# A change to a kernel

A Trainium2 kernel in Tile. Each change is traced through the code before it is run; then its result is given, and at the end why.

## The inputs

From the reference program:

~~~python
D_MODEL = 1024
BATCH = 1
SEQ = 256
DEPTH = 2
GRID_W = 64
CTX_LEN = 256
HEAD_DIM = 64
NA_HEADS = 8
NA_WIN_R = 8
NA_WIN_C = 16
NA_QBLK_C = 16
NA_KBAND_C = 32
FN_GROUPS = 8
FN_GROUP_DIM = 64
WA_HEADS = 8
WA_KV_HEADS = 2
WA_WINDOW = 128
WA_BLOCK = 128
D_FF = 2816
N_BRANCH = 3
N_MOD = 9
ROPE_BASE = 10000.0
EPS = 1e-6
NEG_INF = -1e30
NA_W = NA_HEADS * HEAD_DIM
FN_W = FN_GROUPS * FN_GROUP_DIM
WA_QW = WA_HEADS * HEAD_DIM
WA_KVW = WA_KV_HEADS * HEAD_DIM
BRANCH_W = NA_W
O_NA_K = NA_W
O_NA_V = 2 * NA_W
O_FN = 3 * NA_W
O_WA_Q = O_FN + FN_W
O_WA_K = O_WA_Q + WA_QW
O_WA_V = O_WA_K + WA_KVW
O_GATE = O_WA_V + WA_KVW
P_IN = O_GATE + N_BRANCH * D_MODEL
kernel_name = "hybrid_natten_fnet_swa_prefix_dit"
_drawn_inputs = setup_inputs
def setup_inputs(seed: int = 0) -> dict:
    key = jax.random.key(seed)
    ks = jax.random.split(key, 19)
    D = D_MODEL
    def nrm(k, shape, scale):
        return jax.random.normal(k, shape, jnp.float32) * scale
    return {
        "x": nrm(ks[0], (BATCH, SEQ, D), 1.0),
        "c": nrm(ks[1], (BATCH, D), 1.0),
        "ctx": nrm(ks[2], (BATCH, CTX_LEN, D), 1.0),
        "c_ctx": nrm(ks[3], (D,), 1.0),
        "w_ada": nrm(ks[4], (DEPTH, D, N_MOD * D), D ** -0.5),
        "b_ada": nrm(ks[5], (DEPTH, N_MOD * D), 0.02),
        "g_ffn1": 1.0 + nrm(ks[6], (DEPTH, D), 0.02),
        "ffn1_w13": nrm(ks[7], (DEPTH, D, 2 * D_FF), D ** -0.5),
        "ffn1_w2": nrm(ks[8], (DEPTH, D_FF, D), D_FF ** -0.5),
        "g_mix": 1.0 + nrm(ks[9], (DEPTH, D), 0.02),
        "w_in": nrm(ks[10], (DEPTH, D, P_IN), D ** -0.5),
        "na_bias": nrm(ks[11], (DEPTH, NA_HEADS, 2 * NA_WIN_R - 1, 2 * NA_WIN_C - 1), 0.1),
        "wa_sink": nrm(ks[12], (DEPTH, WA_HEADS), 1.0),
        "w_br": nrm(ks[13], (DEPTH, N_BRANCH, BRANCH_W, D), BRANCH_W ** -0.5),
        "w_out": nrm(ks[14], (DEPTH, D, D), D ** -0.5),
        "g_ffn2": 1.0 + nrm(ks[15], (DEPTH, D), 0.02),
        "ffn2_w13": nrm(ks[16], (DEPTH, D, 2 * D_FF), D ** -0.5),
        "ffn2_w2": nrm(ks[17], (DEPTH, D_FF, D), D_FF ** -0.5),
        "g_final": 1.0 + nrm(ks[18], (D,), 0.02),
    }
def setup_inputs(seed=0):
    import zlib
    import numpy as np
    out = dict(_drawn_inputs(seed))
    spreads = {}
    factors = {'g_ffn1': 4.955,
     'g_mix': 5.431,
     'na_bias': 8.0,
     'wa_sink': 8.0,
     'g_ffn2': 5.591,
     'g_final': 2.904}
    for name, (base, spread) in spreads.items():
        noise = np.random.default_rng([zlib.crc32(name.encode()), seed]).standard_normal(out[name].shape)
        drawn = base * np.exp(spread * noise) if base else spread * noise
        out[name] = jnp.asarray(drawn.astype(out[name].dtype))
    for name, factor in factors.items():
        out[name] = (out[name] * factor).astype(out[name].dtype)
    return out
~~~

## The kernel

This version passes the check below. Parts that the changes do not touch are left out, as marked.

~~~python
from contextlib import ExitStack
import numpy as np
import concourse.bass as bass
from concourse import mybir
F32 = mybir.dt.float32
F32R = mybir.dt.float32r
AF = mybir.ActivationFunctionType
ALU = mybir.AluOpType
PSUM = bass.MemoryType.PSUM
D = 1024
KD = D // 128
DEPTH = 2
NLAT = 256
NCTX = 256
NT = NLAT + NCTX
DFF = 2816
KH = DFF // 2 // 128
HD = 64
GRID_W = 64
ROWS = NLAT // GRID_W
WIN_R = 8
WIN_C = 16
WINDOW = 128
O_NA_Q, O_NA_K, O_NA_V, O_FN, O_WA_Q, O_WA_K, O_WA_V, O_GATE = (
    0, 512, 1024, 1536, 2048, 2560, 2688, 2816)
EPS = 1e-6
NEG = -1e30
SUB = 8
N_SUB = 424
N_ACT = 60
TAIL = 3
FOLD = (1, 2, 3)
EARLY_GATES = 6, 12
DUES = [[0.76, 0.237, 2.231, 2.747, 2.824, 1.036, 0.573, 0.572, 1, 7.458],
        [0.8, 0.9, 1.044, 1.349, 1.9, 0.994, 0.21, 0.494, 2, 5.963]]
class Weights:
    def __init__(self, nc, src, raw_p, w_p):
        self.nc, self.src, self.raw_p, self.w_p = nc, src, raw_p, w_p
        self.order, self.pos = [], 0
        self.loaded = self.n_hi = self.n_lo = 0
        self.raw, self.hi, self.lo = {}, {}, {}
        self.on_tile = None
        self.lo_engine = nc.vector
        self.ahead = 1
    def load_to(self, n):
        while self.loaded < min(n, N_SUB):
            t = self.raw_p.tile([128, SUB * 128], F32, tag="raw", name="raw")
            self.nc.sync.dma_start(out=t, in_=self.src[self.loaded])
            self.raw[self.loaded] = t
            self.loaded += 1
    def hi_to(self, n):
        while self.n_hi < min(n, N_SUB):
            i = self.n_hi
            self.load_to(i + 1)
            wh = self.w_p.tile([128, SUB * 128], F32R, tag="w", name="wh")
            self.nc.scalar.activation(out=wh, in_=self.raw[i], func=AF.Copy)
            self.hi[i] = wh
            self.n_hi += 1
    def lo_to(self, n):
        while self.n_lo < min(n, N_SUB):
            i = self.n_lo
            self.hi_to(i + 1)
            wl = self.w_p.tile([128, SUB * 128], F32R, tag="w", name="wl")
            self.lo_engine.tensor_tensor(out=wl, in0=self.raw.pop(i), in1=self.hi[i].bitcast(F32), op=ALU.subtract)
            self.lo[i] = wl
            self.n_lo += 1
    def align(self, n):
        while self.pos % n:
            self.next(None)
    def next(self, key, width=1):
        n, o = divmod(self.pos, SUB)
        assert o + width <= SUB
        if o == 0:
            self.hi.pop(n - 1, None)
            self.lo.pop(n - 1, None)
            self.lo_to(n + 1)
            self.hi_to(n + 1 + self.ahead)
            self.load_to(self.n_lo + 5)
        elif o == SUB // 2:
            self.lo_to(n + 1 + self.ahead)
        if self.on_tile and o % self.tile_step == 2:
            self.on_tile()
        self.order.append((key, width))
        self.pos += width
        s = slice(o * 128, (o + width) * 128)
        return self.hi[n][:, s], self.lo[n][:, s]
class Background:
    def __init__(self, em):
        self.em = em
        self.steps, self.at = [], 0
        self.done = {(0, 0), (0, 1)}
        self.loads, self.tiles, self.n_loaded = [], {}, 0
        for l in range(DEPTH):
            for g in range(9):
                if (l, g) in self.done:
                    continue
                nv = 2 if (l == 0 or g < 5) else 1
                for j in range(KD):
                    self.loads.append((l, g, j))
                    for v in range(nv):
                        self.steps.append((self._sum, (l, g, j, v, len(self.loads) - 1)))
                self.steps.append((self._fin, (l, g, nv)))
    def load_to(self, n):
        em = self.em
        while self.n_loaded < min(n, len(self.loads)):
            t = em.raw_p.tile([128, D], F32, tag="ada", name="ada", bufs=2)
            em.nc.sync.dma_start(out=t, in_=em.d["w_ada"][self.loads[self.n_loaded]])
            self.tiles[self.n_loaded] = t
            self.n_loaded += 1
    def _sum(self, l, g, j, v, i):
        self.load_to(i + 1)
        self.em.ada_sum(self.tiles[i], l, g, j, v)
        if self.steps[self.at][0] != self._sum or self.steps[self.at][1][4] != i:
            self.tiles.pop(i)
            self.load_to(i + 3)
        return True
    def _fin(self, l, g, nv):
        self.em.ada_finish(l, g, slice(0, nv), slice(0, KD))
        self.done.add((l, g))
    def step(self, n):
        while n > 0 and self.at < len(self.steps):
            f, a = self.steps[self.at]
            self.at += 1
            if f(*a):
                n -= 1
    def need(self, l, g):
        while (l, g) not in self.done:
            self.step(1)
class Norm:
    def __init__(self, em, l, g, n, ready=None):
        self.em, self.l, self.g, self.n, self.ready = em, l, g, n, ready
        self.r, self.sums, self.u, self.hn = {}, {}, {}, {}
        self.work, self.at, self.late = {}, 0, lambda: None
        vs = range(n // 256)
        self.order = [(v, k) for v in vs for k in range(KD)]
    def stage1(self, *vs):
        em, nc = self.em, self.em.nc
        ps = em.ps()
        n = 2 * len(vs)
        for i in range(n):
            s = slice(vs[0] * 256 + i * 128, vs[0] * 256 + (i + 1) * 128)
            nc.tensor.matmul(ps[:, i:i + 1], lhsT=em.ssq[:, s], rhs=em.mean, start=True, stop=em.sq7 is None)
            if em.sq7 is not None:
                nc.tensor.matmul(ps[:, i:i + 1], lhsT=em.sq7[:, s], rhs=em.mean, start=False, stop=True)
        t, r = em.small(), em.small()
        nc.vector.tensor_scalar(out=t[:, :n], in0=ps[:, :n], scalar1=EPS, scalar2=None, op0=ALU.add)
        nc.vector.reciprocal(out=r[:, :n], in_=t[:, :n])
        s = em.small()
        nc.scalar.activation(out=s[:, :n], in_=r[:, :n], func=AF.Sqrt)
        for i, v in enumerate(vs):
            self.sums[v] = s[:, 2 * i:2 * i + 2]
    def stage2(self, *vs):
        em = self.em
        ps = em.ps()
        for i, v in enumerate(vs):
            for j in range(2):
                c = slice(i * 256 + j * 128, i * 256 + (j + 1) * 128)
                em.nc.tensor.matmul(ps[:, c], lhsT=self.sums[v][:, j:j + 1].to_broadcast([128, 128]),
                                    rhs=em.ident, start=True, stop=True)
            self.r[v] = ps[:, i * 256:(i + 1) * 256]
    def _step(self, t):
        em, nc = self.em, self.em.nc
        sh, sc = em.mod[self.l, 3 * self.g], em.mod[self.l, 3 * self.g + 1]
        if t < len(self.order):
            v, k = self.order[t]
            s = slice(v * 256, (v + 1) * 256)
            if v == 0:
                self.u[k] = (em.act(), em.act())
            hs = em.tmp()[:, :256]
            nc.vector.scalar_tensor_tensor(out=hs, in0=self.r[v], scalar=sc[:, v, k:k + 1], in1=em.h[k][:, s],
                                           op0=ALU.mult, op1=ALU.mult)
            nc.scalar.activation(out=self.u[k][0][:, s], in_=hs, func=AF.Identity, bias=sh[:, v, k:k + 1])
            self.work[t] = hs
        if 0 <= t - 1 < len(self.order):
            v, k = self.order[t - 1]
            s = slice(v * 256, (v + 1) * 256)
            hi, lo = self.u[k]
            nc.vector.scalar_tensor_tensor(out=lo[:, s], in0=self.work.pop(t - 1), scalar=sh[:, v, k:k + 1],
                                           in1=hi[:, s].bitcast(F32), op0=ALU.add, op1=ALU.subtract)
    def _first(self, k):
        em, nc = self.em, self.em.nc
        hn, u32 = em.tmp(), em.tmp()
        nc.gpsimd.tensor_tensor(out=hn, in0=em.h[k], in1=self.first_r, op=ALU.mult)
        sh, sc = em.mod[self.l, 3 * self.g], em.mod[self.l, 3 * self.g + 1]
        hi, lo = self.u[k] = em.act(), em.act()
        for out in (hi, u32):
            for v in range(2):
                s = slice(v * 256, (v + 1) * 256)
                nc.scalar.activation(out=out[:, s], in_=hn[:, s], func=AF.Identity,
                                     scale=sc[:, v, k:k + 1], bias=sh[:, v, k:k + 1])
        self.late = lambda: (nc.vector if k % 2 else nc.gpsimd).tensor_tensor(
            out=lo, in0=u32, in1=hi.bitcast(F32), op=ALU.subtract)
    def chunks(self, k):
        if self.ready:
            while self.at < min(k + 2, KD):
                late = self.late
                self._first(self.at)
                late()
                self.at += 1
# ... lines 200 to 214 left out
    def all(self):
        return [self.u[k] for k in range(KD)]
class Emit:
    def __init__(self, ctx, tc, d):
        self.tc, self.nc, self.d = tc, tc.nc, d
        pool = lambda name, bufs, **k: ctx.enter_context(tc.tile_pool(name=name, bufs=bufs, **k))
        self.const = pool("const", 1)
        self.act_p = pool("act", N_ACT)
        self.raw_p = pool("raw", 5)
        self.w_p = pool("w", 8)
        self.mod_p = pool("mod", 2)
        self.sm_p = pool("sm", 4)
        self.ps_p = pool("ps", 8, space=PSUM)
        self.W = Weights(self.nc, d["ws"], self.raw_p, self.w_p)
        self.mod = {}
    def ps(self):
        return self.ps_p.tile([128, 512], F32, tag="ps", name="ps")
    def act(self):
        return self.act_p.tile([128, NT], F32R, tag="act", name="act")
    def tmp(self):
        return self.act_p.tile([128, NT], F32, tag="act", name="tmp")
    def small(self, n=4):
        return self.sm_p.tile([128, n], F32, tag="sm", name="sm", bufs=16)
    def mm3(self, ps, w, x, start, stop):
        mm = self.nc.tensor.matmul
        mm(ps, lhsT=w[0], rhs=x[0], start=start, stop=False)
        mm(ps, lhsT=w[0], rhs=x[1], start=False, stop=False)
        mm(ps, lhsT=w[1], rhs=x[0], start=False, stop=stop)
    def split(self, src, dst, scale=None):
        nc = self.nc
        hi, lo = dst
        if scale is None:
            nc.scalar.activation(out=hi, in_=src, func=AF.Copy)
            nc.vector.tensor_tensor(out=lo, in0=src, in1=hi.bitcast(F32), op=ALU.subtract)
        else:
            nc.scalar.activation(out=hi, in_=src, func=AF.Copy, scale=scale)
            nc.vector.scalar_tensor_tensor(out=lo, in0=src, scalar=scale, in1=hi.bitcast(F32),
                                           op0=ALU.mult, op1=ALU.subtract)
    def ada_sum(self, w, l, g, j, v, half=None):
        if (l, g) not in self.mod:
            self.mod[l, g] = self.mod_p.tile([128, 2, KD], F32, tag=f"mod{g}", name=f"mod{g}")
        m = self.mod[l, g][:, v, j:j + 1]
        ks = slice(0, D) if half is None else slice(half * 512, half * 512 + 512)
        self.nc.vector.tensor_tensor_reduce(out=self.dump[:, ks], in0=w, in1=self.silu_row[:, v, ks], scale=1.0,
                                            scalar=m if half else 0.0, op0=ALU.mult, op1=ALU.add, accum_out=m)
    def ada_finish(self, l, g, vs, js, src=None):
        nc = self.nc
        m = self.mod[l, g][:, vs, js]
        b = self.b_ada[:, l, g, js][:, None, :].to_broadcast(list(m.shape))
        nc.vector.tensor_tensor(out=m, in0=m if src is None else src, in1=b, op=ALU.add)
        if g in (1, 4, 7):
            gain = self.gains[:, l, g // 3, js][:, None, :].to_broadcast(list(m.shape))
            nc.vector.scalar_tensor_tensor(out=m, in0=m, scalar=1.0, in1=gain, op0=ALU.add, op1=ALU.mult)
        elif g in (2, 8):
            nc.vector.tensor_scalar(out=m, in0=m, scalar1=0.5, scalar2=None, op0=ALU.mult)
    def first_loads(self, half):
        self.first_w["scale", half] = [self.tmp() for _ in range(KD)]
        for i, t in enumerate(self.first_w["scale", half]):
            self.nc.sync.dma_start(out=t, in_=self.d["w_ada_sc"][half, i])
        yield
        for k in range(half * 4, half * 4 + 4):
            self.first_w[k] = [self.tmp() for _ in range(2)]
            for i, t in enumerate(self.first_w[k]):
                self.nc.sync.dma_start(out=t, in_=self.d["w_ada"][0, 0, k, :, i * 512:i * 512 + 512])
            if k % 2:
                self.W.load_to(min(3, k // 2 + 1))
    def first_scale(self, half):
        nc = self.nc
        ps, row, pt = self.ps(), self.tmp(), self.ps()
        for i, w in enumerate(self.first_w.pop(("scale", half))):
            nc.tensor.matmul(ps[:2, :], lhsT=self.silu_c[:, i, :], rhs=w, start=i == 0, stop=i == KD - 1)
            if i % 2:
                yield
        nc.scalar.activation(out=row[:2, :], in_=ps[:2, :], func=AF.Copy)
        for j in range(4):
            nc.tensor.matmul(pt[:, 2 * j:2 * j + 2], lhsT=row[:2, j * 128:j * 128 + 128], rhs=self.ident[:2, :2],
                             start=True, stop=True)
        if half == 0:
            self.mod[0, 1] = self.mod_p.tile([128, 2, KD], F32, tag="mod1", name="mod1")
        self.ada_finish(0, 1, slice(0, 2), slice(half * 4, half * 4 + 4),
                        pt[:, :8].rearrange("p (j v) -> p v j", v=2))
    def first_shift(self, k):
        for half, w in enumerate(self.first_w.pop(k)):
            for v in range(2):
                self.ada_sum(w, 0, 0, k, v, half)
        self.ada_finish(0, 0, slice(0, 2), slice(k, k + 1))
    def setup(self):
        nc, d = self.nc, self.d
        c = self.const
        cin = c.tile([128, KD, 2], F32, name="cin")
        nc.sync.dma_start(out=cin, in_=d["c"])
        self.silu_c = c.tile([128, KD, 2], F32, name="silu_c")
        nc.scalar.activation(out=self.silu_c, in_=cin, func=AF.Silu)
        self.ident = c.tile([128, 128], F32, name="ident")
# ... lines 309 to 312 left out
        self.b_ada = c.tile([128, DEPTH, 9, KD], F32, name="b_ada")
        nc.sync.dma_start(out=self.b_ada, in_=d["b_ada"])
        self.gains = c.tile([128, DEPTH, 3, KD], F32, name="gains")
# ... lines 316 to 319 left out
        self.h = [c.tile([128, NT], F32, name=f"h{k}") for k in range(KD)]
# ... lines 321 to 326 left out
        self.silu_row = c.tile([128, 2, D], F32, name="silu_row")
        self.dump = c.tile([128, D], mybir.dt.bfloat16, name="dump")
        self.bg = Background(self)
        self.mean = c.tile([128, 1], F32, name="mean")
        nc.vector.memset(self.mean, 1.0 / D)
        ones = c.tile([1, 128], F32, name="ones")
        nc.vector.memset(ones, 1.0)
        self.W.lo_engine = nc.gpsimd
        for i, t in enumerate(rows):
            ps = self.ps()
# ... lines 337 to 354 left out
        self.g_fin = c.tile([128, KD], F32, name="g_fin")
        self.cos = c.tile([128, NLAT], F32, name="cos")
        self.sin = c.tile([128, NLAT], F32, name="sin")
        self.masks = c.tile([128, 11, NLAT], F32, name="masks")
        nc.gpsimd.memset(self.masks[:, 10, :], 0.0)
        self.sink = c.tile([128, DEPTH, 4, 4], F32, name="sink")
        self.nsink = c.tile([128, DEPTH, 4, 4], F32, name="nsink")
        return norm
    def setup_mix(self):
        nc, d = self.nc, self.d
        nc.sync.dma_start(out=self.g_fin, in_=d["g_final"])
        nc.sync.dma_start(out=self.cos, in_=d["cos"])
        nc.sync.dma_start(out=self.sin, in_=d["sin"])
        nc.sync.dma_start(out=self.masks[:, 8:10, :], in_=d["wa_mask"])
        nc.sync.dma_start(out=self.sink, in_=d["sink"].partition_broadcast(128))
        yield
        nc.gpsimd.tensor_scalar(out=self.nsink, in0=self.sink, scalar1=-1.0, scalar2=None, op0=ALU.mult)
    def mix_loads(self, l):
        self.raw_dft = [self.tmp() for _ in range(2)]
        self.nc.sync.dma_start(out=self.raw_dft[0], in_=self.d["dft_n"])
        self.nc.sync.dma_start(out=self.raw_dft[1][:, :256], in_=self.d["dft_d"])
        self.na_bias_load(l, 0)
        self.na_bias_load(l, 1)
    def stat(self, j, lo, hi, first=False):
# ... lines 379 to 391 left out
        else:
            if self.sq7 is None:
                self.sq7 = self.tmp()
            nc.scalar.activation(out=self.sq7[:, lo:hi], in_=h, func=AF.Square)
    def add_to_h(self, ps, l, g, j, v):
        h = self.h[j][:, v * 256:(v + 1) * 256]
        self.nc.vector.scalar_tensor_tensor(out=h, in0=ps, scalar=self.mod[l, g][:, v, j:j + 1], in1=h,
                                            op0=ALU.mult, op1=ALU.add)
    def project_out(self, tiles, x, l, gate, n, nxt):
        kx = len(x)
        def group(j, lo, hi):
            ps = self.ps()
            for k in range(kx):
                w = self.W.next(tiles(j, k))
                self.mm3(ps[:, :hi - lo], w, (x[k][0][:, lo:hi], x[k][1][:, lo:hi]), k == 0, k == kx - 1)
            for v in range(lo // 256, hi // 256):
                self.add_to_h(ps[:, v * 256 - lo:(v + 1) * 256 - lo], l, gate, j, v)
            if nxt is not None:
                self.stat(j, lo, hi)
        tail = TAIL if nxt is not None and n == NT else 0
        for j in range(KD - tail):
            group(j, 0, n)
        for j in range(KD - tail, KD):
            group(j, 0, NLAT)
        if nxt is None:
            return
        if not tail:
# ... lines 419 to 427 left out
    def ffn(self, l, which, n, norm, nxt):
# ... lines 429 to 431 left out
        def swish(pa, pb):
            s = self.tmp()
            nc.scalar.activation(out=s[:, :n], in_=pa[:, :n], func=AF.Silu)
            nc.vector.tensor_tensor(out=s[:, :n], in0=s[:, :n], in1=pb[:, :n], op=ALU.mult)
            gh, gl = self.act(), self.act()
            self.split(s[:, :n], (gh[:, :n], gl[:, :n]))
            return gh, gl
        def first(passes):
            pss = [self.ps() for _ in range(4)]
            W.lo_engine = nc.gpsimd if norm.ready else nc.vector
            for vs in passes:
                lo, hi = 256 * vs[0], 256 * (vs[-1] + 1)
                for k in range(KD):
# ... lines 445 to 456 left out
                    for q in range(4):
                        w = W.next((w13, l, k * 128, (q % 2) * DFF + (q // 2) * 128))
                        self.mm3(pss[q][:, lo:hi], w, x, k == 0, k == KD - 1)
            W.lo_engine = nc.vector
            W.ahead = 2
            return [swish(pss[0], pss[1]), swish(pss[2], pss[3])]
        for half in range(2):
            g = []
            if half == 0:
                g = first([(0, 1)] if norm.ready else [(0,), (1,)] if n == NT else [(0,)])
                u = norm.all()
                ux = [(a[:, :n], b[:, :n]) for a, b in u]
            self.W.on_tile = lambda: self.bg.step(1)
            self.W.tile_step = 4 if l == 0 else 8
            for i in range(half * KH + len(g), (half + 1) * KH):
# ... lines 472 to 488 left out
    def project_rows(self, l, u, col, lo, hi, before=None):
# ... lines 490 to 492 left out
        for k in range(KD):
# ... lines 494 to 496 left out
            for t, ps in enumerate(pss):
                s = slice(lo + t * 128, lo + (t + 1) * 128)
                mm(ps, lhsT=u[k][0][:, s], rhs=w[0], start=k == 0, stop=False)
                mm(ps, lhsT=u[k][0][:, s], rhs=w[1], start=False, stop=False)
                mm(ps, lhsT=u[k][1][:, s], rhs=w[0], start=False, stop=k == KD - 1)
        return pss
    def split_heads(self, ps):
        out = []
        for a in range(2):
            t = self.act()
            t4 = t.rearrange("p (h s d) -> p h s d", s=2, d=HD)
            src = ps[:, a * 256:(a + 1) * 256].rearrange("p (h d) -> p h d", d=HD)
            self.split(src, (t4[:, :, 0, :], t4[:, :, 1, :]))
            out.append(t)
        return out
    def fourier(self, l, norm, n):
        nc, d = self.nc, self.d
        raw = self.raw_dft
        def lat(k):
            norm.chunks(k)
            if k == 2:
                norm.stage1(1)
            elif k == 4:
                norm.stage2(1)
        def pairs(pss):
            out = []
            for ps in pss:
                t = (self.act(), self.act())
                self.split(ps, t)
                out.append(t)
            return out
        def folded(pss):
            t, a, b = self.tmp(), self.tmp(), self.tmp()
            nc.scalar.activation(out=t, in_=pss[1], func=AF.Copy)
            nc.vector.tensor_tensor(out=a, in0=pss[0], in1=t, op=ALU.add)
            nc.vector.tensor_tensor(out=b, in0=pss[0], in1=t, op=ALU.subtract)
            return a, b
        x = self.project_rows(l, norm.u, O_FN, 0, NLAT, lat)
        norm.chunks(KD + 1)
        parts, x = x, []
        def ctx(k):
            norm.chunks(KD + k)
            if k == 5:
                x.append(folded(parts))
        if n > NLAT:
            parts = self.project_rows(l, norm.u, O_FN, NLAT, n, ctx)
        else:
            norm.chunks(2 * KD)
        yield
        x.append(folded(parts))
        self.W.lo_engine = nc.vector
        yield
        x = [pairs(t) for t in x]
        yield
        dft, = pairs(raw[:1])
        bd = (self.act(), self.act())
        self.split(raw[1][:, :256], (bd[0][:, :256], bd[1][:, :256]))
        yield
        ys, out = [], []
        def along_tokens(fc):
            fs = slice(fc * 128, (fc + 1) * 128)
            pss = []
            for s in range(n // 256):
                ps = self.ps()
                for i, t in enumerate(x[s]):
                    c = slice(i * 256, (i + 1) * 256)
                    self.mm3(ps[:, c], (t[0][:, fs], t[1][:, fs]), (dft[0][:, c], dft[1][:, c]), True, True)
                pss.append(ps)
# ... lines 565 to 571 left out
        def along_channels(fc):
            ps = self.ps()
            for s, y in enumerate(ys[fc]):
                for i in range(2):
                    b, c = slice(i * 128, (i + 1) * 128), slice(i * 256, (i + 1) * 256)
                    self.mm3(ps[:, s * 256:(s + 1) * 256], (bd[0][:, b], bd[1][:, b]),
                             (y[0][:, c], y[1][:, c]), i == 0, i == 1)
            ys[fc] = None
            f = self.act()[:, :n], self.act()[:, :n]
            self.split(ps[:, :n].rearrange("p (s e k) -> p s e k", e=2, k=128),
                       [a.rearrange("p (s k e) -> p s e k", e=2, k=128) for a in f])
            out.append(f)
# ... lines 584 to 588 left out
        along_channels(3)
        yield out
    def na_bias_load(self, l, p):
        self.nc.sync.dma_start(out=self.masks[:, p % 2 * 4:p % 2 * 4 + 4, :], in_=self.d["na_bias"][l, p])
    def attention(self, makers, fill):
        nc = self.nc
        blocks = []
        def scores(b, i):
            nk, k0 = len(b["kc"]) * 128, b["kc"][0] * 128
            hp, qt = divmod(i, 2)
            qs = slice(b["q0"] + qt * 128, b["q0"] + qt * 128 + 128)
            ps = self.ps()
            q, k, k_lo = b["q"][hp], b["k"][hp], b["k"][2 + hp]
            nc.tensor.matmul(ps[:, :nk], lhsT=q[:, qs], rhs=k[:, k0:k0 + nk], start=True, stop=False)
            nc.tensor.matmul(ps[:, :nk], lhsT=q[:, qs], rhs=k_lo[:, k0:k0 + nk], start=False, stop=True)
            return ps[:, :nk]
        def weights(b, i, ps):
# ... lines 606 to 612 left out
            nc.scalar.activation(out=e[:, :nk], in_=e[:, :nk], func=AF.Exp, scale=-1.0, bias=nm,
                                 accum_out=b["sum"][:, i:i + 1])
            if b["sink"] is not None:
                nc.scalar.activation(out=b["es"][:, i:i + 1], in_=b["sink"][:, i:i + 1], func=AF.Exp, bias=nm)
            b["p"].append(e)
        def normalise(b, i0, i1):
            nk = len(b["kc"]) * 128
            r, s = b["r"][:, i0:i1], b["sum"][:, i0:i1]
            if b["sink"] is not None:
                nc.vector.tensor_tensor(out=s, in0=s, in1=b["es"][:, i0:i1], op=ALU.add)
                yield
            nc.vector.reciprocal(out=r, in_=s)
            yield
            for i in range(i0, i1):
                e = b["p"][i][:, :nk]
                nc.vector.tensor_scalar(out=e, in0=e, scalar1=b["r"][:, i:i + 1], scalar2=None, op0=ALU.mult)
        def transposes(b, c):
            ps = self.ps()
            for i in range(4):
                nc.tensor.transpose(ps[:, i * 128:(i + 1) * 128], b["p"][i][:, c * 128:(c + 1) * 128], self.ident)
            t = (self.act(), self.act())
            nc.scalar.activation(out=t[0], in_=ps, func=AF.Copy)
            b["pt"][c] = (t, ps)
        def small_part(b, c):
            t, ps = b["pt"][c]
            nc.vector.tensor_tensor(out=t[1], in0=ps, in1=t[0].bitcast(F32), op=ALU.subtract)
        def values(b, c):
            n = len(b["kc"])
            if c == 0:
                b["ps"] = self.ps(), self.ps()
            t, _ = b["pt"].pop(c)
            for hp in range(2):
                cs = slice(hp * 256, hp * 256 + 256)
                v = b["v"](b["kc"][c], hp)
                for j in range(2):
                    nc.tensor.matmul(b["ps"][hp][:, :256], lhsT=v, rhs=t[j][:, cs],
                                     start=c == 0 and j == 0, stop=c == n - 1 and j == 1)
            if c == n - 1:
                b["t"] = self.tmp()
                for hp in range(2):
                    for j in range(2):
                        nc.scalar.activation(out=b["t"][hp * 64:hp * 64 + 64, j * 256:j * 256 + 256],
                                             in_=b["ps"][hp][j * 64:j * 64 + 64, :256], func=AF.Copy)
        def gather(b):
            add = nc.vector if b is blocks[-1] else nc.gpsimd
            t = b.pop("t")
            add.tensor_tensor(out=b["o"][:, b["q0"]:b["q0"] + 256], in0=t[:, :256], in1=t[:, 256:], op=ALU.add)
            b["left"]()
        def at(g, first, n):
            i, c = divmod(g - first, 4)
            if 0 <= i < len(makers):
                if n is None:
                    n = len(blocks[i]["kc"])
                if c < n:
                    return blocks[i], c
            return None
        for g in range(4 * len(makers) + 8):
            if g % 4 == 0 and g // 4 < len(makers):
                b = makers[g // 4]()
                for name in ("nm", "sum", "es", "r"):
                    b[name] = self.small()
                b["p"], b["pt"] = [], {}
                blocks.append(b)
            x = at(g, 0, 4)
            ps = scores(*x) if x else None
            norms = []
            for i in range(2):
                y = at(g, 3 + 2 * i, 1)
                if y:
                    norms.append(normalise(y[0], 2 * i, 2 * i + 2))
            def more():
                for y in norms:
                    next(y, None)
            more()
            y = at(g, 7, None)
            if y:
                small_part(*y)
            more()
            y = at(g, 6, None)
            if y:
                transposes(*y)
            for i in range(max(0, g // 4 - 4), len(blocks)):
                b = blocks[i]
                if g == 4 * i + 8 + len(b["kc"]) - 1 and "t" in b:
                    gather(b)
            more()
            if x:
                weights(*x, ps)
                if g % 4 == 3 and x[0]["after"]:
                    x[0]["after"]()
            y = at(g, 7, None)
            if y:
                values(*y)
            fill((g + 1) / 4)
        for b in blocks:
            if "t" in b:
                gather(b)
    def mix(self, l, norm, nxt):
        nc, W = self.nc, self.W
        ctxq = l < DEPTH - 1
        n = NT if ctxq else NLAT
        per = n // 256
        fourier = self.fourier(l, norm, n)
        next(fourier)
        u = norm.all()
        if l == 0:
            next(self.mix_setup, None)
        v_na = [self.split_heads(ps) for ps in self.project_rows(
            l, u, O_NA_V, 0, NT, lambda k: next(fourier) if k in FOLD else None)]
        res, pending, later, items, spare, clock = {}, [], [], [], [], [0]
        def project(name, cols, n, evac):
            ps = self.ps()
            for k in range(KD):
                w = W.next(("w_in", l, k * 128, cols))
                self.mm3(ps[:, :n], w, (u[k][0][:, :n], u[k][1][:, :n]), k == 0, k == KD - 1)
                if k == KD - 1:
                    pending.append([evac(name, ps, n), 0])
                yield
        def stack(name, hi, lo, n):
            a, b = self.act(), self.act()
            x, y = slice(0, 64), slice(64, 128)
            if "q" in name[0]:
                moves = (a, x, hi, x), (a, y, lo, x), (b, x, lo, y), (b, y, hi, y)
                res[name] = a, b
            else:
                c, d = self.act(), self.act()
                moves = ((a, x, hi, x), (a, y, hi, x), (b, x, hi, y), (b, y, hi, y),
                         (c, x, lo, x), (c, y, lo, x), (d, x, lo, y), (d, y, lo, y))
                res[name] = a, b, c, d
            for t, i, s, j in moves:
                nc.sync.dma_start(out=t[i, :n].bitcast(F32), in_=s[j, :n].bitcast(F32))
        def plain(scale):
            def evac(name, ps, n):
                hi, lo = self.act(), self.act()
                nc.scalar.activation(out=hi[:, :n], in_=ps[:, :n], func=AF.Copy, scale=scale)
                yield
                nc.vector.scalar_tensor_tensor(out=lo[:, :n], in0=ps[:, :n], scalar=scale,
                                               in1=hi[:, :n].bitcast(F32), op0=ALU.mult, op1=ALU.subtract)
                stack(name, hi, lo, n)
            return evac
        def rope(scale):
            def evac(name, ps, n):
                t, r = self.tmp()[:, :n], self.tmp()[:, :NLAT]
                nc.scalar.activation(out=t, in_=ps[:, :n], func=AF.Copy)
                for b in range(4):
                    o = 32 * (b ^ 1)
                    nc.sync.dma_start(out=r[32 * b:32 * b + 32], in_=t[o:o + 32, :NLAT])
                yield 2
                for x, y, z, op in ((t, t, self.cos, ALU.mult), (r, r, self.sin, ALU.mult), (t, t, r, ALU.add)):
                    nc.gpsimd.tensor_tensor(out=x[:, :NLAT], in0=y[:, :NLAT], in1=z, op=op)
                yield 1
                hi, lo = self.act(), self.act()
                nc.scalar.activation(out=hi[:, :n], in_=t, func=AF.Copy, scale=scale)
                yield
                nc.vector.scalar_tensor_tensor(out=lo[:, :n], in0=t, scalar=scale, in1=hi[:, :n].bitcast(F32),
                                               op0=ALU.mult, op1=ALU.subtract)
                stack(name, hi, lo, n)
            return evac
        def raw(name, ps, n):
            if not spare:
                t = self.tmp()
                spare.extend(t[:, i:i + n] for i in range(0, NT, n))
            t = spare.pop()
            nc.scalar.activation(out=t, in_=ps[:, :n], func=AF.Copy)
            res[name] = t
            yield
        def turn(name, ps, n):
            t = self.tmp()
            nc.scalar.activation(out=t, in_=ps, func=AF.Copy)
            yield
            pt = self.ps()
            for i in range(4):
                nc.tensor.transpose(pt[:, i * 128:(i + 1) * 128], t[:, i * 128:(i + 1) * 128], self.ident)
            yield
            res[name] = self.split_heads(pt)
        def push(due, name, cols, n, evac):
            items.append((due, project(name, cols, n, evac)))
        P = DUES[l]
        for p in range(4):
            due = max(0.0, P[0] * p - P[1])
            push(due, ("nk", p), O_NA_K + 128 * p, NT, plain(1.0))
            push(due, ("nq", p), O_NA_Q + 128 * p, n, plain(0.125))
        push(P[2], "wv", O_WA_V, NT, turn)
        push(P[3], ("wk", 0), O_WA_K, NT, rope(1.0))
        for p in range(4):
            push(P[4] + P[5] * p, ("wq", p), (O_WA_Q + p * 64, O_WA_Q + (p + 4) * 64), n, rope(0.125))
            if p:
                push(P[4] + P[5] * p + P[6], ("gate", p - 1), O_GATE + (p - 1) * D, n, raw)
        n_early = EARLY_GATES[l]
        for i in range(3, n_early):
            push(P[9] + P[7] * (i - 3), ("gate", i), O_GATE + i % 3 * D + i // 3 * 128, n, raw)
        total, points = 0, [(0.0, 0)]
        for due, _ in items:
            total += KD
            if points[-1][0] == due:
                points[-1] = (due, total)
            else:
                points.append((due, total))
        done = [0]
        def pieces(n, force=False):
            for _ in range(n):
                for job in pending + later:
                    if job[1] <= clock[0] or force:
                        break
                else:
                    return
                wait = next(job[0], "end")
                if wait == "end":
                    (pending if job in pending else later).remove(job)
                else:
                    job[1] = clock[0] + (wait or 0)
        def fill(t, n=P[8]):
            k, t = total, t / per
            for (t0, s0), (t1, s1) in zip(points, points[1:]):
                if t <= t1:
                    k = round(s0 + (s1 - s0) * (t - t0) / (t1 - t0))
                    break
            if t <= 0:
                k = points[0][1]
            clock[0] += 1
            pieces(n)
            while done[0] < k:
                if next(items[0][1], 0) == 0:
                    items.pop(0)
                else:
                    done[0] += 1
        def ready(name):
            while name not in res:
                pieces(1, True)
            return res[name]
        o_na, o_wa = [], []
        def split_out(o, p):
            hi, lo = self.act()[:, :n], self.act()[:, :n]
            nc.scalar.activation(out=hi, in_=o[p][:, :n], func=AF.Copy)
            yield
            nc.vector.tensor_tensor(out=lo, in0=o[p][:, :n], in1=hi.bitcast(F32), op=ALU.subtract)
            o[p] = hi, lo
        def left(o, p, lat):
            if o is o_na and (not lat or not ctxq):
                return lambda: later.append([split_out(o, p), 0])
            return lambda: None
        def na_block(p, lat):
            def make():
                if lat:
                    o_na.append(self.tmp())
                return dict(q=ready(("nq", p)), k=ready(("nk", p)), q0=0 if lat else NLAT, o=o_na[p], sink=None,
                            kc=[0, 1, 2, 3] if lat else [2, 3], init=[3e38] * 4, left=left(o_na, p, lat),
                            after=(lambda: self.na_bias_load(l, p + 2)) if lat and p < 2 else None,
                            mask=[p % 2 * 4 + i if lat else 10 for i in range(4)],
                            v=lambda kc, hp: v_na[kc][p // 2][:, (p % 2 * 2 + hp) * 128:(p % 2 * 2 + hp + 1) * 128])
            return make
        def wa_block(p, lat):
            def make():
                if lat:
                    o_wa.append(self.tmp())
                v = ready("wv")
                return dict(q=ready(("wq", p)), k=ready(("wk", 0)), q0=0 if lat else NLAT, o=o_wa[p],
                            sink=self.sink[:, l, p, :], left=left(o_wa, p, lat), kc=[0, 1, 2, 3] if lat else [2, 3], after=None,
                            init=[self.nsink[:, l, p, i:i + 1] for i in range(4)],
                            mask=[8 + i % 2 if lat else 10 for i in range(4)],
                            v=lambda kc, hp: v[kc // 2][:, (kc % 2 * 2 + hp) * 128:(kc % 2 * 2 + hp + 1) * 128])
            return make
        makers = [mk(p, lat) for mk in (na_block, wa_block) for p in range(4) for lat in ([True, False] if ctxq else [True])]
        fill(0.0)
        pieces(4)
        f = next(fourier)
        W.lo_engine = nc.gpsimd
        self.attention(makers, fill)
        W.lo_engine = nc.vector
        while pending or later:
            pieces(1, True)
        early = [ready(("gate", i)) for i in range(n_early)]
        self.merge(l, u, (o_na, f, o_wa), early, n, nxt)
    def merge(self, l, u, branches, early, n, nxt):
        nc, W = self.nc, self.W
        s32, s = [], []
        def split_s(x):
            t = (self.act(), self.act())
            self.split(x[:, :n], (t[0][:, :n], t[1][:, :n]))
            return t[0][:, :n], t[1][:, :n]
        def gates(j):
            sg = []
            for b in range(3):
                if early:
                    t = x = early.pop(0)
                else:
                    t, x = self.tmp(), self.ps()
                    for k in range(KD):
                        w = W.next(("w_in", l, k * 128, O_GATE + b * D + j * 128))
                        self.mm3(x[:, :n], w, (u[k][0][:, :n], u[k][1][:, :n]), k == 0, k == KD - 1)
                nc.scalar.activation(out=t[:, :n], in_=x[:, :n], func=AF.Sigmoid)
                sg.append(t)
            return sg
        parts = branches[0], branches[1], [split_s(x) for x in branches[2]]
        sgs = gates(0)
        for j in range(KD):
            sg = sgs
            if j < KD - 1:
                sgs = gates(j + 1)
            if j == KD - 1:
                s = [split_s(x) for x in s32]
            for b in range(3):
                ps = self.ps()
                for k in range(4):
                    rows = (k * 64, (k + 4) * 64) if b == 2 else k * 128
                    w = W.next((("w_br", b), l, rows, j * 128))
                    self.mm3(ps[:, :n], w, parts[b][k], k == 0, k == 3)
                nc.vector.tensor_tensor(out=sg[b][:, :n], in0=sg[b][:, :n], in1=ps[:, :n], op=ALU.mult)
            t = self.tmp()
            add = nc.gpsimd.tensor_tensor if j < KD - 1 else nc.vector.tensor_tensor
            add(out=t[:, :n], in0=sg[0][:, :n], in1=sg[1][:, :n], op=ALU.add)
            add(out=t[:, :n], in0=t[:, :n], in1=sg[2][:, :n], op=ALU.add)
            s32.append(t)
        s.append(split_s(s32[-1]))
        self.bg.need(l, 5)
        self.project_out(lambda j, k: ("w_out", l, k * 128, j * 128), s, l, 5, n, nxt)
    def finish(self, norm, out):
        nc = self.nc
        for k in range(KD):
            t = self.tmp()
            nc.vector.scalar_tensor_tensor(out=t[:, :NLAT], in0=self.h[k][:, :NLAT], scalar=self.g_fin[:, k:k + 1],
                                           in1=norm.r[0], op0=ALU.mult, op1=ALU.mult)
            nc.sync.dma_start(out=out[k], in_=t[:, :NLAT])
def emit(tc, d, out):
    with ExitStack() as ctx:
        e = Emit(ctx, tc, d)
        ctx.enter_context(tc.manual_schedule())
        norm = e.setup()
        for l in range(DEPTH):
            n = NT if l < DEPTH - 1 else NLAT
            mixed, last, nxt = Norm(e, l, 1, NT), Norm(e, l, 2, n), Norm(e, l + 1, 0, n)
            e.ffn(l, 1, NT, norm, mixed)
            e.mix(l, mixed, last)
            e.ffn(l, 2, n, last, nxt)
            norm = nxt
        e.finish(norm, out)
        assert -(-e.W.pos // SUB) == N_SUB, e.W.pos / SUB
    return e.W.order
def constants():
    f = np.float32
    t = np.arange(NLAT)
    nf = HD // 4
    inv = (f(10000.0) ** (-np.arange(nf, dtype=f) / f(nf))).astype(f)
    ang = np.concatenate([(t // GRID_W).astype(f)[:, None] * inv, (t % GRID_W).astype(f)[:, None] * inv], -1)
    cos, sin = np.cos(ang).T, np.sin(ang).T
    band = np.where(np.abs(t[:, None] - t[None]) <= WINDOW, 0.0, NEG).astype(f).reshape(2, 128, NLAT)
    ang_n = 2 * np.pi * (np.outer(t, t) % NLAT) / NLAT
    ang_n = ang_n[:NLAT // 2]
    dft_n = np.concatenate([wave(ang_n[:, i::2]) for i in range(2) for wave in (np.cos, np.sin)], -1)
    e = np.arange(HD)
    ang_d = 2 * np.pi * (np.outer(e, e) % HD) / HD
    eye = np.eye(2)
    dft_d = np.concatenate([np.kron(eye, np.cos(ang_d)), -np.kron(eye, np.sin(ang_d))], -1) / 128.0
    return {
        "ident": np.eye(128, dtype=f),
        "cos": np.concatenate([cos] * 4, 0),
        "sin": np.concatenate([-sin, sin] * 2, 0),
        "wa_mask": band.transpose(1, 0, 2),
        "dft_n": dft_n,
        "dft_d": dft_d,
    }
def pack(inputs, order):
    w = {k: np.asarray(v) for k, v in inputs.items()}
    a = {k: np.ascontiguousarray(v, dtype=np.float32) for k, v in constants().items()}
    fm = lambda t: t.reshape(t.shape[:-1] + (t.shape[-1] // 128, 128))
    h = np.concatenate([w["x"][0], w["ctx"][0]], 0)
    a["h"] = h.T.reshape(KD, 128, NT)
    a["c"] = fm(np.stack([w["c"][0], w["c_ctx"]])).transpose(2, 1, 0)
    a["c_row"] = np.stack([w["c"][0], w["c_ctx"]]).reshape(4, 512)
    a["b_ada"] = w["b_ada"].reshape(DEPTH, 9, KD, 128).transpose(3, 0, 1, 2)
# ... lines 983 to 993 left out
    inside = np.tile(inside, (ROWS, ROWS))
# ... lines 995 to 997 left out
    a["sink"] = np.stack([s[:, :4], s[:, :4], s[:, 4:], s[:, 4:]], -1)
    ws = np.zeros((N_SUB, 128, SUB * 128), np.float32)
    pos = 0
    def idx(i, n):
        if isinstance(i, tuple):
            return np.concatenate([np.arange(j, j + 64) for j in i])
        return np.arange(i, i + n)
    for key, width in order:
        if key is None:
            pos += 1
            continue
        name, l, r, c = key
        src = w[name[0]][l, name[1]] if isinstance(name, tuple) else w[name][l]
        n, o = divmod(pos, SUB)
        if not isinstance(r, tuple):
            src = src[r:r + 128]
# ... lines 1014 to 1020 left out
SHAPES = {
    "ws": (N_SUB, 128, SUB * 128), "w_ada": (DEPTH, 9, KD, 128, D), "w_ada_sc": (2, KD, 128, 512), "c_row": (4, 512), "h": (KD, 128, NT),
    "c": (128, KD, 2), "b_ada": (128, DEPTH, 9, KD), "gains": (128, DEPTH, 3, 8), "g_final": (128, 8),
    "na_bias": (DEPTH, 4, 128, 4, NLAT), "sink": (DEPTH, 4, 4), "ident": (128, 128),
# ... lines 1025 to 1027 left out
def kernel(**inputs):
# ... lines 1029 to 1032 left out
    d = {k: nc.dram_tensor(f"in_{k}", s, F32, kind="ExternalInput").ap() for k, s in SHAPES.items()}
    out = nc.dram_tensor("out_y", (KD, 128, NLAT), F32, kind="ExternalOutput").ap()
# ... lines 1035 to 1041 left out
~~~

## The check

Each version is built for the chip and then run in the instruction-level simulator with its race detector on. The run must end, and the outputs must be finite and agree with the reference within bounds. A version can fail by a data race, a semaphore race, a deadlock, NaN or inf, wrong values, a read of memory that it has not written, or a refusal by the build. The simulator fills memory that was never written with NaN and refuses most reads of bytes that still belong to an earlier tile. Tile gives a tile its slot at its first write; tiles of one tag take their slots in the order in which the code first writes them, while other ready work may be reordered; a deadlock over slots is found when the kernel is built. The race detector takes semaphore waits and drains, with what follows from them, as order. Queue order serves between TensorE's matmuls and transposes, except in the row-tile case below; on another engine it does not order a compute instruction's write after an earlier compute instruction's read, whatever the distance. It also counts as data races, when nothing orders them, two engines on one PSUM bank and 32-partition quadrant, reads included; two matmuls from different row tiles of one tiling mode into one bank and quadrant; and two Pool instructions in which different Q7 cores both read or both write the same 16 partitions, the cores being counted from each operand's start partition. A wait on an engine's compute instruction covers its earlier compute instructions. Most reads of SBUF or PSUM bytes last written under another tensor's name are refused, padding included.

## Change 1, to the kernel above

~~~diff
--- before.py
+++ after.py
@@ -61,7 +61,11 @@
             i = self.n_lo
             self.hi_to(i + 1)
             wl = self.w_p.tile([128, SUB * 128], F32R, tag="w", name="wl")
-            self.lo_engine.tensor_tensor(out=wl, in0=self.raw.pop(i), in1=self.hi[i].bitcast(F32), op=ALU.subtract)
+            raw, n = self.raw.pop(i), SUB * 128
+            step = n if self.lo_engine is self.nc.vector else n // 4
+            for o in range(0, n, step):
+                s = slice(o, o + step)
+                self.lo_engine.tensor_tensor(out=wl[:, s], in0=raw[:, s], in1=self.hi[i][:, s].bitcast(F32), op=ALU.subtract)
             self.lo[i] = wl
             self.n_lo += 1
     def align(self, n):
@@ -763,7 +767,7 @@
                 yield 1
                 hi, lo = self.act(), self.act()
                 nc.scalar.activation(out=hi[:, :n], in_=t, func=AF.Copy, scale=scale)
-                yield
+                yield 1
                 nc.vector.scalar_tensor_tensor(out=lo[:, :n], in0=t, scalar=scale, in1=hi[:, :n].bitcast(F32),
                                                op0=ALU.mult, op1=ALU.subtract)
                 stack(name, hi, lo, n)
@@ -779,11 +783,11 @@
         def turn(name, ps, n):
             t = self.tmp()
             nc.scalar.activation(out=t, in_=ps, func=AF.Copy)
-            yield
+            yield 1
             pt = self.ps()
             for i in range(4):
                 nc.tensor.transpose(pt[:, i * 128:(i + 1) * 128], t[:, i * 128:(i + 1) * 128], self.ident)
-            yield
+            yield 1
             res[name] = self.split_heads(pt)
         def push(due, name, cols, n, evac):
             items.append((due, project(name, cols, n, evac)))
@@ -844,7 +848,7 @@
         def split_out(o, p):
             hi, lo = self.act()[:, :n], self.act()[:, :n]
             nc.scalar.activation(out=hi, in_=o[p][:, :n], func=AF.Copy)
-            yield
+            yield 1
             nc.vector.tensor_tensor(out=lo, in0=o[p][:, :n], in1=hi.bitcast(F32), op=ALU.subtract)
             o[p] = hi, lo
         def left(o, p, lat):
~~~

### Trace

1. The hunks, in order.
 - `lo_to`: on a non-vector `lo_engine`, the subtraction into `wl` (tag "w", 8 slots, [128, 1024] F32R) becomes four of 256 columns. It reads `raw` and `self.hi[i]`.
 - `rope`: `yield` becomes `yield 1` between `hi` and `lo` (tag "act", 60 slots).
 - `turn`: both yields become `yield 1`, touching tmp `t` (act), `pt` (tag "ps", 8 banks) and the two `split_heads` tiles.
 - `split_out`: `yield 1` between `hi` and `lo` (act), holding `o[p]`.

2. `lo_to` coverage. With n = 1024 and step = 256, o takes 0, 256, 512, 768, and the last slice is 768:1024. Every column of `wl` is written once. On the vector engine step = 1024 gives one trip. If `is` ever compared two wrappers and gave False, the four slices would still cover the tile. `self.raw.pop(i)` now happens once, before the loop, after `hi_to(i + 1)` has called `load_to(i + 1)`, so both sources exist.

3. `lo_to` legality and order. All operands are SBUF, start at partition 0 and sit at offsets of 1024 bytes, so GpSimd may take them. Could two Pool slices collide between Q7 cores? Each operand starts at partition 0, so core k serves 16k..16k+15 in all four, and the columns are disjoint. The slot of `wl` is taken at the first slice. Later slices stand behind it on the same queue, past its wait for the old readers. The matmuls read slices such as `self.lo[n][:, s]`, whose writers Tile tracks; the release of `raw` depends on all accessors, so the next DMA waits for the fourth read. No ordering gap remains.

4. How the number is used: `job[1] = clock[0] + (wait or 0)`, and a job runs if `job[1] <= clock[0] or force`. `fill` does `clock[0] += 1` once, then `pieces(n)` with n = P[8]. For layer 0, n = 1. A job stepped at clock c is next considered at c+1 under either yield, and forced calls ignore the number. The initial `pieces(4)` sees only `nk` 0 and `nq` 0, both `plain` and untouched. Layer 0 therefore emits the same order.

5. Does layer 1 (n = 2) change the weight stream? `W.next` is called in `project`, driven by `done[0] < k`, and k depends on t only. `pieces` never advances an item, so `order` is unchanged, as is the 424 assertion.

6. Layer 1 completions of projections, from `points` (totals 32, 48, 64, 72, 80, 88, 96, ...): k after g=5 is 64; g=6 is 86, since due 1.5 precedes 1.044 in the list; g=7 is 89; g=11 is 100; g=15 is 116; g=19 is 132. So wv and wk finish at g=6, wq0 at 7, wq1 at 11, gate0 at 12, wq2 at 15, wq3 at 19.

7. New piece order, two per fill:
 - g7: turn copy, wk copy. g8: transposes, wq0 copy. g9: split_heads, wk products.
 - g10: wk hi, wq0 products. g11: wk lo and stack, wq0 hi. g12: wq0 lo and stack, wq1 copy.
 - g13: gate0. g14: wq1 products, split 0 hi. g15: wq1 hi, split 0 lo. g16: wq1 lo, wq2 copy.
 - g18: wq2 products, split 1 hi. g19: wq2 hi, split 1 lo. g20: wq2 lo, wq3 copy.
 - g22: wq3 products, split 2 hi. g23: wq3 hi, split 2 lo. g24: wq3 lo, gate3.
 
 Is anything late for `ready`? wk, wv and wq0 are wanted at g16 and exist by g12. wq1, wanted at g20, exists at g16; wq2, wanted at g24, at g20; wq3, wanted at g28, at g24. `ready` would force them in any case, and the final `while pending or later` empties every split before `merge` unpacks `o_na`.

8. PSUM, 8 tiles. Does the hold of `pt` overfill it? At the end of g6 the pending wv and wk and the open wq0 hold 3. At g7 with one transpose tile and two value tiles that is 6. The fill frees wv and wk and opens wq1: wq0, wq1, transpose, two values = 5. At g8 scores make 6; once they are read `pt` makes 6 again, and wq0's copy gives 5. At g9 scores make 6, then `split_heads(pt)` frees one. Later fills hold at most one pending and one or two projected tiles beside these. The count stays under 8.

9. Act tiles, 60 slots. Earlier splits turn one `o_na` tile into two sooner, which is the real suspicion. Fixed: `u` 16, `f` 8. Of `v_na`'s 8, four go over g11..14 and four over g19..22. Probability tiles after `weights` are 9, 6, 7, 8 for g mod 4 = 0..3, with up to 3 transposed tiles beside them.
 - g11 fill: 24 + v_na 7 + na q/k set 6 + wv 2 + wk stacking 6 + wq0 1 + o 1 + 9 = 56.
 - g12 at weights: 24 + 7 + 6 + 2 + 4 + wq0 2 + o 1 + 12 = 58.
 - g16: 24 + 4 + 6 + 2 + 2 + gate 1 + o 3 + 12 = 54.
 - g20: 24 + 3 + 6 + 2 + 2 + 1 + o 5 + 12 = 55.
 - g24: 24 + 6 + 2 + 2 + 2 + o 7 + 12 = 55.
 - g28: 24 + 6 + 2 + 3 + o 9 + 12 = 56.

10. The same sum for the old order. There wk's copy came at g8, wk's stack at g11 and wq0's products at g12, so at g12 weights wq0 held `t` and `r`: also 2, giving 58. The count at g12 is not raised. The opening of `weights` is partly left out and may hold a further temporary, but it would add the same to both versions at g12, and every other point counted is lower. The slot count closes against a build deadlock.

11. Do values survive the longer gaps? In `rope`, `t` and `hi` are tile objects read by the `lo` instruction, which keeps their slots. In `turn`, `t` lives until the transposes and `pt` until `split_heads`; nothing rewrites either. In `split_out`, `o[p]` has no writer after the gather in layer 1 (`ctxq` False, one block per p). In layer 0 the split starts after the context gather. `raw` only takes halves (in layer 0 the whole) of its own spare tile, named per gate. Each read still meets the bytes its own producer wrote.

12. Weighing. The arithmetic is the same elementwise subtraction in slices, and the rest moves instructions in trace order, with dependencies tracked by Tile. The riskiest new access is the earlier `lo` of `split_out` in the tight act pool. It is closed by the g12 count of 58 in both orders and counts of at most 56 where the splits move. The residual doubt is the hidden lines of `weights`. The forecast is a pass.

Verdict before the run: it passes the check (chance of passing: 90 in 100).

### Result

The version deadlocked.

~~~text
DeadlockException: Deadlock detected!
Tile wh_291 (needed by I-292, InstActivation from kernel.py::56) is waiting for a slot of tag 'w' of pool 'w' (bufs=8); all of that tag's slots are held by wh_259, wh_266, wh_273, wh_282, wl_261, wl_268, wl_275, wl_284.
Tile raw_334 (needed by I-335, InstDMACopy from kernel.py::48) is waiting for a slot of tag 'raw' (without tag= or offset=, a tile's tag is its name) of pool 'raw' (bufs=5); all of that tag's slots are held by raw_289, raw_298, raw_307, raw_316, raw_325.
If the tiles on a line above must be live at the same time, raise bufs= for their tag or give some of them another tag.
  line 1039, in kernel: with tile.TileContext(nc) as tc:
~~~

## Trying a fix

The first line says wh_291 wants a ninth slot of tag 'w', whose 8 slots hold four wh and four wl. From wh_282 to wh_291 are nine numbers: wh, its copy, wl, four subtractions, raw and its DMA. That leaves none for a matmul. The change caused this: `raw, n = self.raw.pop(i), SUB * 128` rebinds the parameter `n` of `lo_to`, which `while self.n_lo < min(n, N_SUB)` reads again. After one trip the bound is min(1024, 424) = 424, so all weight tiles are converted before the first reader. The second line follows: raw_289 to raw_325, spaced by nine, fill the 5 slots and raw_334 waits. The repair must keep the request in `n` and the width under another name; more slots would not end the loop early. No other changed line rebinds a bound.

~~~diff
--- before.py
+++ after.py
@@ -62,7 +62,7 @@
             self.hi_to(i + 1)
             wl = self.w_p.tile([128, SUB * 128], F32R, tag="w", name="wl")
-            raw, n = self.raw.pop(i), SUB * 128
-            step = n if self.lo_engine is self.nc.vector else n // 4
-            for o in range(0, n, step):
+            raw, cols = self.raw.pop(i), SUB * 128
+            step = cols if self.lo_engine is self.nc.vector else cols // 4
+            for o in range(0, cols, step):
                 s = slice(o, o + step)
                 self.lo_engine.tensor_tensor(out=wl[:, s], in0=raw[:, s], in1=self.hi[i][:, s].bitcast(F32), op=ALU.subtract)
~~~

With the width in `cols`, `lo_to` stops at the requested tile, so matmuls that release wh and wl are again emitted between conversions, as in the passing kernel. The patch adds no tile or access. The first fault may have hidden another: the new yields move the act tiles of layer 1, where the trace counts up to 58 of 60 with part of `weights` left out. The old order has the same count at g12, so a pass is likely. Chance of passing: 88 in 100.

The patched version passed the check.

The pass confirms that the rebound `n` was the whole fault the check saw, and that no slot deadlock lay behind it; the patched version was not run on a chip. The patch cures the fault and gives up nothing: the four slices and every `yield 1` stay. No run tested the yield hunks alone, and no other printed line needs mending.

## Why change 1 failed

Before the change, `lo_to` never reassigned its parameter `n`, so each call stopped at the tile asked for, and the matmuls emitted after it released the pairs. The rebinding was unconditional, so it would act on the vector engine too.

On a chip. The build stops while the instructions are being ordered, so no program exists and nothing reaches a chip.

The trace in hindsight. Step 2 covers the columns of one `wl` rightly but misses the fault. It wrote "With n = 1024 and step = 256", then traced only the inner `for`. It treated `n` as a fresh name and never went back to the `while` header, although `def lo_to(self, n):` and that header are both printed. One more test of the header by hand would have given the bound 424 in place of the count that the caller asked for.

Step 3 discussed the slot of `wl` for one tile and closed with "No ordering gap remains" without counting tag "w". Steps 8 to 10 counted PSUM and act tiles, and step 10's "The slot count closes against a build deadlock" covered only the act pool. Step 12 then called the change "the same elementwise subtraction in slices", though it also changed how many tiles one call emits. The patched version passed with the yields kept, so the doubt that step 12 left about the hidden lines of `weights` was not what failed.

To carry over. When a change adds a local inside a `while` whose test is evaluated again, check that the name is not a parameter or bound of that test, and run the header a second time by hand. If one call can now emit more tiles, count the slots of their tag before the first reader.
